# A change to a kernel

A Trainium2 kernel in Tile. Each change is traced through the code before it is run; then its result is given, and at the end why.

## The reference

~~~python
import jax, jax.numpy as jnp
from jax import lax
import numpy as np
D_MODEL = 1024
BATCH = 1
SEQ = 512
DEPTH = 2
CHUNK = 64
N_MIXERS = 2
N_LAYERS_A = (DEPTH + N_MIXERS - 1) // N_MIXERS
N_LAYERS_B = DEPTH // N_MIXERS
CONV_A_WIDTH = 31
CONV_B_WIDTH = 3
N_GROUPS = 4
EXPERTS_PER_GROUP = 8
N_EXPERTS = N_GROUPS * EXPERTS_PER_GROUP
TOP_K = 2
D_EXPERT = D_MODEL // 2
ROUTE_BLOCK = 128
ALPHA = (2.0 * DEPTH) ** 0.25
BETA = (8.0 * DEPTH) ** -0.25
LN_EPS = 1e-5
kernel_name = "hybrid_conv_hmoe_deepnorm_adaln"
def layer_norm(x, g, b):
    xf = x.astype(jnp.float32)
    mu = jnp.mean(xf, axis=-1, keepdims=True)
    var = jnp.mean(jnp.square(xf - mu), axis=-1, keepdims=True)
    y = (xf - mu) * lax.rsqrt(var + LN_EPS)
    return (y * g.astype(jnp.float32) + b.astype(jnp.float32)).astype(x.dtype)
def causal_depthwise_conv(u, w):
    k = w.shape[0]
    return lax.conv_general_dilated(
        u, w[:, None, :].astype(u.dtype), window_strides=(1,), padding=[(k - 1, 0)],
        dimension_numbers=("NWC", "WIO", "NWC"), feature_group_count=u.shape[-1])
def conformer_conv(h, w_in, b_in, w_dw, b_dw, ln_g, ln_b, w_out, b_out):
    a, g = jnp.split(h @ w_in + b_in, 2, axis=-1)
    u = a * jax.nn.sigmoid(g)
    u = causal_depthwise_conv(u, w_dw) + b_dw
    u = jax.nn.silu(layer_norm(u, ln_g, ln_b))
    return u @ w_out + b_out
def short_gated_conv(h, w_in, w_dw, w_out):
    gb, gc, v = jnp.split(h @ w_in, 3, axis=-1)
    u = causal_depthwise_conv(gc * v, w_dw)
    return (gb * u) @ w_out
def hierarchical_moe(h, w_group, b_group, w_router, b_router, w_gate, w_up, w_down):
    bsz, seq, d = h.shape
    t = bsz * seq
    xf = h.reshape(t, d)
    g_logits = (xf @ w_group + b_group).astype(jnp.float32)
    g_probs = jax.nn.softmax(g_logits, axis=-1)
    g_idx = jnp.argmax(g_logits, axis=-1).astype(jnp.int32)
    g_w = jnp.take_along_axis(g_probs, g_idx[:, None], axis=-1)
    e_logits = (xf @ w_router + b_router).astype(jnp.float32).reshape(t, N_GROUPS, EXPERTS_PER_GROUP)
    e_logits = jnp.take_along_axis(e_logits, g_idx[:, None, None], axis=1)[:, 0]
    e_probs = jax.nn.softmax(e_logits, axis=-1)
    top_p, top_e = lax.top_k(e_probs, TOP_K)
    top_p = top_p / jnp.sum(top_p, axis=-1, keepdims=True)
    weights = (g_w * top_p).reshape(-1)
    flat_e = (g_idx[:, None] * EXPERTS_PER_GROUP + top_e.astype(jnp.int32)).reshape(-1)
    n_assign = t * TOP_K
    order = jnp.argsort(flat_e)
    sorted_e = flat_e[order]
    sorted_tok = (order // TOP_K).astype(jnp.int32)
    counts = jnp.zeros((N_EXPERTS,), jnp.int32).at[flat_e].add(1)
    starts = jnp.cumsum(counts) - counts
    padded = (counts + ROUTE_BLOCK - 1) // ROUTE_BLOCK * ROUTE_BLOCK
    pad_ends = jnp.cumsum(padded)
    pad_starts = pad_ends - padded
    dest = pad_starts[sorted_e] + (jnp.arange(n_assign, dtype=jnp.int32) - starts[sorted_e])
    n_slots = n_assign + N_EXPERTS * ROUTE_BLOCK
    n_blocks = n_slots // ROUTE_BLOCK
    slot_tok = jnp.full((n_slots,), t, jnp.int32).at[dest].set(sorted_tok)
    block_start = jnp.arange(n_blocks, dtype=jnp.int32) * ROUTE_BLOCK
    block_e = jnp.minimum(jnp.sum(pad_ends[None, :] <= block_start[:, None], axis=-1), N_EXPERTS - 1)
    x_pad = jnp.concatenate([xf, jnp.zeros((1, d), xf.dtype)], axis=0)
    xb = x_pad[slot_tok].reshape(n_blocks, ROUTE_BLOCK, d)
    def expert_block(args):
        xblk, e = args
        hid = jax.nn.silu(xblk @ w_gate[e]) * (xblk @ w_up[e])
        return hid @ w_down[e]
    yb = lax.map(expert_block, (xb, block_e)).reshape(n_slots, d)
    contrib = weights[order][:, None].astype(xf.dtype) * yb[dest]
    y = jnp.zeros((t, d), xf.dtype).at[sorted_tok].add(contrib)
    return y.reshape(bsz, seq, d)
def setup_inputs(seed: int = 0) -> dict:
    key = jax.random.key(seed)
    ks = jax.random.split(key, 26)
    D, F = D_MODEL, D_EXPERT
    nrm = lambda k, shape, s: jax.random.normal(k, shape, jnp.float32) * s
    return {
        "x": nrm(ks[0], (BATCH, SEQ, D), 1.0),
        "c": nrm(ks[1], (BATCH, D), 1.0),
        "ada_w": nrm(ks[2], (DEPTH, D, 6 * D), 0.5 * D ** -0.5),
        "ada_b": nrm(ks[3], (DEPTH, 6 * D), 0.01),
        "a_w_in": nrm(ks[4], (N_LAYERS_A, D, 2 * D), D ** -0.5),
        "a_b_in": nrm(ks[5], (N_LAYERS_A, 2 * D), 0.01),
        "a_w_dw": nrm(ks[6], (N_LAYERS_A, CONV_A_WIDTH, D), CONV_A_WIDTH ** -0.5),
        "a_b_dw": nrm(ks[7], (N_LAYERS_A, D), 0.01),
        "a_ln_g": 1.0 + nrm(ks[8], (N_LAYERS_A, D), 0.01),
        "a_ln_b": nrm(ks[9], (N_LAYERS_A, D), 0.01),
        "a_w_out": nrm(ks[10], (N_LAYERS_A, D, D), BETA * D ** -0.5),
        "a_b_out": nrm(ks[11], (N_LAYERS_A, D), 0.01),
        "b_w_in": nrm(ks[12], (N_LAYERS_B, D, 3 * D), D ** -0.5),
        "b_w_dw": nrm(ks[13], (N_LAYERS_B, CONV_B_WIDTH, D), CONV_B_WIDTH ** -0.5),
        "b_w_out": nrm(ks[14], (N_LAYERS_B, D, D), BETA * D ** -0.5),
        "mix_ln_g": 1.0 + nrm(ks[15], (DEPTH, D), 0.01),
        "mix_ln_b": nrm(ks[16], (DEPTH, D), 0.01),
        "ffn_ln_g": 1.0 + nrm(ks[17], (DEPTH, D), 0.01),
        "ffn_ln_b": nrm(ks[18], (DEPTH, D), 0.01),
        "r_w_group": nrm(ks[19], (DEPTH, D, N_GROUPS), D ** -0.5),
        "r_b_group": nrm(ks[20], (DEPTH, N_GROUPS), 0.01),
        "r_w_expert": nrm(ks[21], (DEPTH, D, N_EXPERTS), D ** -0.5),
        "r_b_expert": nrm(ks[22], (DEPTH, N_EXPERTS), 0.01),
        "e_w_gate": nrm(ks[23], (DEPTH, N_EXPERTS, D, F), D ** -0.5),
        "e_w_up": nrm(ks[24], (DEPTH, N_EXPERTS, D, F), D ** -0.5),
        "e_w_down": nrm(ks[25], (DEPTH, N_EXPERTS, F, D), BETA * F ** -0.5),
    }
def reference(x, c, ada_w, ada_b, a_w_in, a_b_in, a_w_dw, a_b_dw, a_ln_g, a_ln_b, a_w_out, a_b_out,
              b_w_in, b_w_dw, b_w_out, mix_ln_g, mix_ln_b, ffn_ln_g, ffn_ln_b,
              r_w_group, r_b_group, r_w_expert, r_b_expert, e_w_gate, e_w_up, e_w_down):
    c_act = jax.nn.silu(c)
    for i in range(DEPTH):
        mods = (c_act @ ada_w[i] + ada_b[i])[:, None, :]
        sh_m, sc_m, g_m, sh_f, sc_f, g_f = jnp.split(mods, 6, axis=-1)
        h = x * (1.0 + sc_m) + sh_m
        j = i // N_MIXERS
        if i % N_MIXERS == 0:
            y = conformer_conv(h, a_w_in[j], a_b_in[j], a_w_dw[j], a_b_dw[j],
                               a_ln_g[j], a_ln_b[j], a_w_out[j], a_b_out[j])
        else:
            y = short_gated_conv(h, b_w_in[j], b_w_dw[j], b_w_out[j])
        x = layer_norm(ALPHA * x + (1.0 + g_m) * y, mix_ln_g[i], mix_ln_b[i])
        h = x * (1.0 + sc_f) + sh_f
        y = hierarchical_moe(h, r_w_group[i], r_b_group[i], r_w_expert[i], r_b_expert[i],
                             e_w_gate[i], e_w_up[i], e_w_down[i])
        x = layer_norm(ALPHA * x + (1.0 + g_f) * y, ffn_ln_g[i], ffn_ln_b[i])
    return x
_drawn_inputs = setup_inputs
def setup_inputs(seed=0):
    import zlib
    import numpy as np
    out = dict(_drawn_inputs(seed))
    spreads = {}
    factors = {'a_b_in': 7.358,
     'a_b_dw': 4.652,
     'a_ln_g': 5.368,
     'a_ln_b': 7.573,
     'a_b_out': 3.825,
     'mix_ln_b': 2.744,
     'ffn_ln_g': 2.949,
     'ffn_ln_b': 8.099,
     'r_b_group': 4.645,
     'r_b_expert': 6.759}
    for name, (base, spread) in spreads.items():
        noise = np.random.default_rng([zlib.crc32(name.encode()), seed]).standard_normal(out[name].shape)
        drawn = base * np.exp(spread * noise) if base else spread * noise
        out[name] = __import__('jax').numpy.asarray(drawn.astype(out[name].dtype))
    for name, factor in factors.items():
        out[name] = (out[name] * factor).astype(out[name].dtype)
    return out
~~~

## The kernel

This version passes the check below. Parts that the changes do not touch are left out, as marked.

~~~python
from collections import deque
from contextlib import ExitStack
from itertools import zip_longest
import concourse.bass as bass
import concourse.tile as tile
from concourse import mybir
from concourse._compat import with_exitstack
F32 = mybir.dt.float32
F32R = mybir.dt.float32r
BF = mybir.dt.bfloat16
I32 = mybir.dt.int32
AF = mybir.ActivationFunctionType
OP = mybir.AluOpType
AX = mybir.AxisListType
ET = mybir.EngineType
D = 1024
SEQ = 512
KD = 8
NQ = 4
DEPTH = 2
NE = 32
NG = 4
CAP = 64
TAPS = 31
ALPHA = (2.0 * DEPTH) ** 0.25
EPS = 1e-5
RING = 6
NW2 = 21
LAST = 3
BIG = 1e30
FAR = 4096.0
PASSES = ((2, 2), (1, 1, 1, 1), (4,), (2, 2), (3, 1), (2, 2), (4,), (2, 2), (2, 2), (3, 1), (4,), (2, 2), (2, 2),
          (2, 2), (4,), (1, 1, 1, 1))
NP = len(PASSES)
SLOTS = [n for p in PASSES for n in p]
FIRST = [sum(len(p) for p in PASSES[:g]) for g in range(NP)]
RANKS = [-2, -1] + [0] * (NE - 2)
for _r, _p in enumerate(sorted(range(2, NE), key=lambda p: (-SLOTS[p], p))):
    RANKS[_p] = _r
STEPS = (0, 2, 2, 2, 2, 1, 1, 0)
TAPS_PE = (0, 0, 0, 0, 0, 0, 0, 10)
TAPS_G = (12, 12, 12, 12, 12, 11, 11, 6)
@with_exitstack
def trunk_kernel(ctx: ExitStack, tc: tile.TileContext, x, c, ada_w, ada_b, a_w_in, a_b_in, a_w_dw, a_b_dw,
                 a_ln_g, a_ln_b, a_w_out, a_b_out, b_w_in, b_w_dw, b_w_out, mix_ln_g, mix_ln_b, ffn_ln_g,
                 ffn_ln_b, r_w_group, r_b_group, r_w_expert, r_b_expert, e_w_gate, e_w_up, e_w_down, out,
                 dbg=None, stop=None):
    nc = tc.nc
    sb = ctx.enter_context(tc.tile_pool(name="sb", bufs=1))
    pp = ctx.enter_context(tc.tile_pool(name="pp", bufs=1, space=bass.MemoryType.PSUM))
    ctx.enter_context(tc.manual_schedule())
    V, S, G, PE = nc.vector, nc.scalar, nc.gpsimd, nc.tensor
    def T(shape, dt, tag, bufs=1):
        return sb.tile(shape, dt, name=tag, tag=tag, bufs=bufs)
    def W(shape, dt=F32):
        return sb.tile(shape, dt, name="w2", tag="w2", bufs=NW2)
    def M(shape, dt=F32):
        return sb.tile(shape, dt, name="w4", tag="w4", bufs=4)
    PB = {"a": 4, "b": 2, "c": 2}
    def P(tag, shape=(128, 512)):
        return pp.tile(list(shape), F32, name="p" + tag, tag=tag, bufs=PB[tag])
    def bc(ap, shape):
        return ap.to_broadcast(shape)
    todo, have = deque(), deque()
    state = {"out": 0}
    ids = {}
    def pump(n=RING):
        while todo and state["out"] < n:
            have.append(todo.popleft()())
            state["out"] += 1
    def unit():
        return have.popleft()
    def done(n=1):
        state["out"] -= n
        pump()
    def R(shape):
        return sb.tile(shape, F32, name="ring", tag="ring", bufs=RING)
    def u_ada(i, r, kp):
        def f():
            t = R([128, 2, 2048])
            nc.sync.dma_start(t, ada_w[i, kp * 256:(kp + 1) * 256, r * 2048:(r + 1) * 2048]
                              .rearrange("(k p) n -> p k n", p=128))
            return t
        return f
    def u_ada1(i, v, kq):
        def f():
            t = R([128, 4, D])
            w = ada_w[i, kq * 512:(kq + 1) * 512, v * D:(v + 1) * D].rearrange("(k p) n -> p k n", p=128)
            for z in (slice(0, 3), slice(3, 4)) if kq else (slice(0, 4),):
                nc.sync.dma_start(t[:, z], w[:, z])
            return t
        return f
    def u_ain(q):
        def f():
            t = R([128, KD, 2, 256])
            for h in (1, 0):
                nc.sync.dma_start(t[:, :, h, :], a_w_in[0, :, h * D + q * 256:h * D + q * 256 + 256]
                                  .rearrange("(k p) n -> p k n", p=128))
            return t
        return f
    def u_bin(nb):
        def f():
            t = R([128, 3, KD, 128])
            for z, part in enumerate((1, 2, 0)):
                nc.sync.dma_start(t[:, z], b_w_in[0, :, part * D + nb * 128:part * D + nb * 128 + 128]
                                  .rearrange("(k p) n -> p k n", p=128))
            return t
        return f
    def u_out(w, h):
        def f():
            t = R([128, 4, D])
            nc.sync.dma_start(t, w[h * 512:(h + 1) * 512, :].rearrange("(k p) n -> p k n", p=128))
            return t
        return f
    def experts(i, g):
        if g == 0:
            return [slice(0, 1), slice(1, 2)]
        if (i, g) not in ids:
            ids[i, g] = [bass.ds(nc.values_load(ids[i][:1, p:p + 1], engines=[ET.SP], min_val=0, max_val=NE - 1), 1)
                         for p in range(FIRST[g], FIRST[g] + len(PASSES[g]))]
        return ids[i, g]
    def u_gu(i, g, u):
        def f():
            n = 4 // len(PASSES[g])
            t = R([128, 4 // n, n, 2, 512])
            for s, e in enumerate(experts(i, g)):
                for z, w in enumerate((e_w_gate, e_w_up)):
                    nc.sync.dma_start(t[:, s, :, z, :], w[i, e, u * n * 128:(u + 1) * n * 128, :]
                                      .rearrange("o (k p) n -> p (o k) n", p=128))
            return t
        return f
    def u_dn(i, g, u):
        def f():
            n = 4 // len(PASSES[g])
            t = R([128, 4 // n, n, D])
            for s, e in enumerate(experts(i, g)):
                nc.sync.dma_start(t[:, s], e_w_down[i, e, u * n * 128:(u + 1) * n * 128, :]
                                  .rearrange("o (k p) n -> p (o k) n", p=128))
            return t
        return f
    def q_ada(i, r):
        return [u_ada(i, r, kp) for kp in range(4)]
    todo += [u_ada1(0, 1, 0), u_ada1(0, 1, 1), u_ain(0), u_ada1(0, 0, 0), u_ada1(0, 0, 1)]
    rest = deque(q_ada(0, 1) + q_ada(0, 2) + q_ada(1, 0))
    for nb, n in enumerate(STEPS):
        todo += [u_ain(nb // 2)] if nb and nb % 2 == 0 else []
        todo += [rest.popleft() for _ in range(n)]
    for i in range(DEPTH):
        if i == 1:
            todo += [u_bin(nb) for nb in range(3)] + [u_ada1(1, 4, 0), u_ada1(1, 4, 1)] + [u_bin(nb) for nb in range(3, KD)]
        else:
            todo += list(rest)[:-1]
        todo += [u_out((a_w_out, b_w_out)[i][0], h) for h in range(2)]
        todo += [u_ada1(1, 5, 0), u_ada1(1, 5, 1)] if i else list(rest)[-1:] + q_ada(1, 1)
        for g in range(NP):
            n = len(PASSES[g])
            todo += [u_gu(i, g, u) for u in range(2 * n)] + [u_dn(i, g, u) for u in range(n)]
    rows = [W([128, 128]) for _ in range(5)]
    RC = {}
    def prow(E, t, r, ap):
        n = ap.shape[0]
        E.dma_start(rows[t][r:r + n, :], ap)
        return r + n
    r = prow(nc.sync, 0, 0, c.rearrange("o (r p) -> (o r) p", p=128))
    prow(nc.sync, 0, r, ada_b.rearrange("l (r p) -> (l r) p", p=128))
    X = T([128, NQ, D], F32, "X")
# ... lines 167 to 180 left out
    def half(q, h):
        return X[:, q, h * 512:(h + 1) * 512]
    def load_router(i):
        t = W([128, KD, NG + NE])
        S.dma_start(t[:, :, :NG], r_w_group[i].rearrange("(k p) n -> p k n", p=128))
        S.dma_start(t[:, :, NG:], r_w_expert[i].rearrange("(k p) n -> p k n", p=128))
        return t
    def fold_router(i, rw, aff, off):
        p = P("c")
        for k in range(KD):
            PE.matmul(p[:, :NG + NE], bc(off[:, k:k + 1], [128, 128]), rw[:, k, :], start=k == 0, stop=k == KD - 1)
        V.tensor_add(rb[:, i, :], rb[:, i, :], p[:, :NG + NE])
        V.tensor_mul(rw, rw, bc(aff[:, :, None], [128, KD, NG + NE]))
    IOTA = dict(allow_small_or_imprecise_dtypes=True)
    jp = W([128, 128], I32)
    G.iota(jp, pattern=[[1, 128]], base=0, channel_multiplier=-1)
    ident = T([128, 128], F32, "ident")
    V.tensor_scalar(ident, jp, 0.0, None, op0=OP.is_equal)
    before = T([128, 128], BF, "before")
    V.tensor_scalar(before, jp, 0.0, None, op0=OP.is_gt)
    ones_b = T([128, 128], BF, "ones_b")
    V.memset(ones_b, 1.0)
    mw = W([128, 128])
    V.memset(mw, 1.0 / D)
    few = T([128, 6], F32, "few")
    epst, warm, shb = few[:, 0:1], few[:, 1:2], few[:, 2:6]
    V.memset(epst, EPS)
    U = T([128, KD * SEQ], F32, "RC")
    ut = [U[:, (nb % 4) * 544:(nb % 4) * 544 + TAPS - 1 + SEQ] for nb in range(KD)]
    for nb in range(4):
        G.memset(ut[nb][:, :TAPS - 1], 0.0)
    slot = T([128, 128], F32, "slot")
    G.iota(slot, pattern=[[1, 128]], base=0, channel_multiplier=0, **IOTA)
    rev = T([128, NE], F32, "rev")
    G.iota(rev, pattern=[[-1, NE]], base=NE, channel_multiplier=0, **IOTA)
    lim = T([1, 8], F32, "lim")
    G.iota(lim, pattern=[[CAP, 8]], base=0, channel_multiplier=0, **IOTA)
    ecol = T([NE, 4], F32, "ecol")
    G.iota(ecol[:, 0:1], pattern=[[0, 1]], base=0, channel_multiplier=1, **IOTA)
    V.tensor_scalar(ecol[:, 1:2], ecol[:, 0:1], -1.0, float(NE), op0=OP.mult, op1=OP.add)
    V.tensor_scalar(ecol[:, 2:3], ecol[:, 0:1], 2.0, None, op0=OP.is_ge)
    V.tensor_scalar(ecol[:, 3:4], ecol[:, 0:1], 2.0, 0.0, op0=OP.subtract, op1=OP.min)
# ... lines 223 to 245 left out
    def columns(t, n, dst):
        p = P("b")
        PE.transpose(p[:, :n], rows[t][:n, :], ident[:n, :n])
        V.tensor_copy(dst, p[:, :n])
    def pcol(name, j, n=1):
        return colP[:, RC[name] + j:RC[name] + j + n]
    columns(0, 104, colA)
    cact = T([128, KD], F32, "cact")
    S.activation(cact, colA[:, :KD], AF.Silu)
    cw = W([128, KD, 32])
    V.tensor_copy(cw, bc(cact[:, :, None], [128, KD, 32]))
    mods = [T([128, 48], F32, f"mods{i}") for i in range(DEPTH)]
    class Ada:
        def __init__(self, i, v, tag, n=2):
            self.i, self.v, self.n, self.tag, self.k, self.p = i, v, n, tag, 0, None
        def step(self, n=1):
            for _ in range(n):
                if self.p is None:
                    self.p = P(self.tag, (128, 256 * self.n))
                w = unit()
                c = 256 * self.n
                for kk in range(4 // self.n):
                    for j in range(4):
                        PE.matmul(self.p[32 * j:32 * j + 32, :], cw[:, self.k, :], w[:, kk, j * c:(j + 1) * c],
                                  start=self.k == 0, stop=self.k == KD - 1)
                    self.k += 1
                done()
            return self
        def copy(self):
            self.s = W([128, 256 * self.n])
            S.activation(self.s, self.p, AF.Copy)
            return self
        def finish(self):
            i, s, n = self.i, self.s, 2 * self.n
            q = P(self.tag, (128, 256 * self.n))
            for b in range(n):
                PE.transpose(q[:, b * 128:(b + 1) * 128], s[:, b * 128:(b + 1) * 128], ident)
            o = self.v * 8
            z = slice(o, o + 4 * n)
            V.tensor_add(mods[i][:, z].rearrange("p (j b) -> p b j", b=n),
                         q.rearrange("p (b j r) -> p b j r", b=n, r=32)[:, :, :, 0],
                         colA[:, 8 + i * 48:][:, z].rearrange("p (j b) -> p b j", b=n))
            for v in (1, 2, 4, 5):
                if self.v <= v < self.v + self.n:
                    V.tensor_scalar(mod(i, v), mod(i, v), 1.0, None, op0=OP.add)
    def mod(i, v):
        return mods[i][:, v * 8:v * 8 + 8]
    def affine(g, b, sc, sh):
        a = T([128, KD], F32, "affA", 2)
        o = T([128, KD], F32, "affB", 2)
        V.tensor_mul(a, g, sc)
        V.tensor_mul(o, b, sc)
        V.tensor_add(o, o, sh)
        return a, o
    def row(cols, scale=1.0, tag="b"):
        res = []
        for h in range(2):
            p = P(tag)
            for b in range(4):
                PE.transpose(p[:, b * 128:(b + 1) * 128], bc(cols[:, h * 4 + b:h * 4 + b + 1], [128, 128]), ident)
            res.append(W([128, 512]))
            S.activation(res[h], p, AF.Copy, scale=scale)
        return res
    def split(hi, lo, x, E=None):
        S.activation(hi, x, AF.Copy)
        (E or V).tensor_sub(lo, x, hi.bitcast(F32))
    def mm3(p, ah, al, bh, bl, start, stop):
        PE.matmul(p, ah, bh, start=start, stop=False)
        PE.matmul(p, ah, bl, start=False, stop=False)
        PE.matmul(p, al, bh, start=False, stop=stop)
    def spread(halves, then=None, between=None):
        st = T([128, 2, 6], F32, "bst", 2)
        for h in range(2):
            V.bn_stats(st[:, h, :], halves[h])
            if between and not h:
                between()
        mv = T([128, 4], F32, "mv", 2)
        V.bn_aggr(mv[:, 0:2], st)
        if then:
            then()
        S.activation(mv[:, 2:3], mv[:, 1:2], AF.Sqrt, bias=epst, scale=1.0)
        return mv
    def invert(mv):
        V.reciprocal(mv[:, 2:3], mv[:, 2:3])
        V.tensor_scalar(mv[:, 3:4], mv[:, 0:1], mv[:, 2:3], -1.0, op0=OP.mult, op1=OP.mult)
    def ln(q, then=None):
        mv = spread([half(q, 0), half(q, 1)], then)
        invert(mv)
        for h in range(2):
            if h:
                V.tensor_scalar(half(q, h), half(q, h), mv[:, 2:3], mv[:, 3:4], op0=OP.mult, op1=OP.add)
            else:
                S.activation(half(q, h), half(q, h), AF.Identity, bias=mv[:, 3:4], scale=mv[:, 2:3])
    def to_channels(q, a, o):
        res = []
        for h in range(2):
            p = P("c", (128, 4, 128))
            t = W([128, 4, 128])
            for b in range(4):
                k = h * 4 + b
                PE.transpose(p[:, b, :], X[:, q, k * 128:(k + 1) * 128], ident)
            for b in range(4):
                k = h * 4 + b
                if h == 0:
                    S.activation(t[:, b, :], p[:, b, :], AF.Identity, bias=o[:, k:k + 1], scale=a[:, k:k + 1])
                else:
                    V.tensor_scalar(t[:, b, :], p[:, b, :], a[:, k:k + 1], o[:, k:k + 1], op0=OP.mult, op1=OP.add)
            res.append(t)
        return res
    def scale_rows(q, a, o):
        for h in range(2):
            G.tensor_mul(half(q, h), half(q, h), a[h])
            G.tensor_add(half(q, h), half(q, h), o[h])
    class Out:
        def __init__(self, grow):
            self.w, self.grow, self.ws, self.u, self.ready = [unit(), unit()], grow, {}, {}, -1
        def fold(self, k):
            self.ws[k] = []
            for h in range(2):
                z = self.w[k // 4][:, k % 4, h * 512:(h + 1) * 512]
                G.tensor_mul(z, z, self.grow[h])
                hi = W([128, 512], F32R)
                S.activation(hi, z, AF.Copy)
                self.ws[k].append((hi, W([128, 512], F32R), z))
        def low(self, k):
            self.ready = k
            for hi, lo, z in self.ws[k]:
                V.tensor_sub(lo, z, hi.bitcast(F32))
            if k % 4 == 3:
                done()
        def early(self, k, u):
            t = W([128, 512], F32R), W([128, 512], F32R)
            split(*t, u)
            self.u[k] = t
        def run(self, uT, pre, uh, ul, extra, turn, copies, logits, choose, fill):
            def u(k):
                if k not in self.u:
                    pre(k)
                    S.activation(uh[:, k, :], uT[k // 2][:, k % 2, :], AF.Copy)
            def u_low(k):
                if k not in self.u:
                    V.tensor_sub(ul[:, k, :], uT[k // 2][:, k % 2, :], uh[:, k, :].bitcast(F32))
                    self.u[k] = uh[:, k, :], ul[:, k, :]
            def prod(k, q, halves=(0, 1)):
                qs = slice(q * 128, (q + 1) * 128)
                ukh, ukl = self.u[k]
                for h in halves:
                    mm3(acc[q, h], ukh[:, qs], ukl[:, qs], *self.ws[k][h][:2], start=k == 0, stop=k == KD - 1)
# ... lines 394 to 459 left out
    def columns_of_taps():
        for t, n, dst in ((1, n1, colP), (2, 128, dwc[:, :128]), (3, 120, dwc[:, 128:]), (4, 24, dwb)):
            columns(t, n, dst)
    class Shift:
        def spread(self):
            self.c = W([128, KD, 32])
            V.tensor_copy(self.c, bc(mod(0, 0)[:, :, None], [128, KD, 32]))
        def step(self, w):
            p = P("b", (128, 128))
            for k in range(KD):
                for j in range(4):
                    PE.matmul(p[32 * j:32 * j + 32, :], self.c[:, k, :], w[:, k, j // 2, j % 2 * 128:j % 2 * 128 + 128],
                              start=k == 0, stop=k == KD - 1)
            self.s = W([128, 128])
            S.activation(self.s, p, AF.Copy)
        def finish(self):
            q = P("b", (128, 128))
            PE.transpose(q, self.s, ident)
            V.tensor_add(shb.rearrange("p (h e) -> p h e", h=2), q.rearrange("p (h e r) -> p h e r", h=2, r=32)[:, :, :, 0],
                         pcol("b_in", 0, 16).rearrange("p (h e) -> p h e", h=2)[:, :, :2])
    uT = [M([128, 2, SEQ]) for _ in range(4)]
    vt = [uT[k // 2][:, k % 2, :] for k in range(KD)]
    def conv(nb):
        u = ut[nb]
        def src(j):
            return u[:, j:j + SEQ], dwc[:, j * 8 + nb:j * 8 + nb + 1]
        ne, ng = TAPS_PE[nb], TAPS_G[nb]
# ... lines 487 to 493 left out
        if ne:
            pe = P("a")
            for j in range(ne):
                PE.matmul(pe, diag[nb][j // 4][:, j % 4, :], src(ng + j)[0], start=j == 0, stop=j == ne - 1)
        acc = [P("b"), P("b")]
        for n, j in enumerate(range(ng + ne, TAPS)):
            a, wj = src(j)
            if n == 1 and nb >= 2:
                V.scalar_tensor_tensor(acc[n], a, wj, m0, op0=OP.mult, op1=OP.subtract)
            elif n < 2:
                V.tensor_scalar(acc[n], a, wj, 0.0 if n else pcol("b_dw", nb), op0=OP.mult, op1=OP.add)
            else:
                V.scalar_tensor_tensor(acc[n % 2], a, wj, acc[n % 2], op0=OP.mult, op1=OP.add)
        if nb == KD - 1:
            V.tensor_add(vp, vp, acc[1])
            V.tensor_add(vp, vp, pe)
            V.tensor_add(vt[nb], vp, acc[0])
        else:
            t = W([128, 512])
            V.tensor_copy(t, acc[1])
            V.tensor_add(t, t, acc[0])
            if ne:
                V.tensor_add(t, t, pe)
            G.tensor_add(vt[nb], vp, t)
    diag = {}
    def build_diag(nb):
        diag[nb] = [W([128, 4, 128]) for _ in range(0, TAPS_PE[nb], 4)]
        for j in range(TAPS_PE[nb]):
            t = TAPS_G[nb] + j
            S.activation(diag[nb][j // 4][:, j % 4, :], ident, AF.Copy, scale=dwc[:, t * 8 + nb:t * 8 + nb + 1])
    def moments(k):
        sq = W([128, 512])
        S.activation(sq, vt[k], AF.Square)
        for z, src in enumerate((vt[k], sq)):
            for q in range(NQ):
                PE.matmul(pm[32 * q:32 * q + 32, z, :], mw[:, 32 * q:32 * q + 32], src[:, q * 128:(q + 1) * 128],
                          start=k == 0 and z == 0, stop=k == KD - 1 and z == 1)
    def gate(nb):
        pg, pa = pga[nb]
        b = shb if nb < 2 else pcol("b_in", 0, 16)
        sg = W([128, 512])
        S.activation(sg, pg, AF.Sigmoid, bias=b[:, 2 + nb:3 + nb] if nb < 2 else b[:, 8 + nb:9 + nb], scale=1.0)
        V.scalar_tensor_tensor(ut[nb][:, TAPS - 1:], pa, b[:, nb:nb + 1], sg, op0=OP.add, op1=OP.mult)
    first, share, pga = Ada(0, 0, "b", 1), Shift(), {}
    rounds = [Ada(0, 2, "c"), Ada(0, 4, "c"), Ada(1, 0, "c")]
    full = None
    w = None
    for nb in range(KD):
        if nb % 2 == 0:
            w = unit()
        s = slice((nb % 2) * 128, (nb % 2) * 128 + 128)
        pg, pa = pga[nb] = P("a"), P("a")
        for p, h in ((pg, 1), (pa, 0)):
            for k in range(KD):
                PE.matmul(p, w[:, k, h, s], hT[:, k, :], start=k == 0, stop=k == KD - 1)
                if nb == 1 and h:
                    if k == 1:
                        first.finish()
                        share.spread()
                    elif k == 3:
                        share.step(w)
                    elif k == 6:
                        share.finish()
                        gate(0)
                        conv(0)
            if nb == 0:
                first.step()
                if not h:
                    first.copy()
                    columns_of_taps()
            if h and full:
                full.finish()
                full = None
        if nb == 1:
# ... lines 568 to 571 left out
        if nb % 2 == 1:
            done()
        if nb == 2:
            p = P("c")
            PE.matmul(p, mw, vt[0], start=True, stop=True)
            m0 = W([128, 512])
            S.activation(m0, p, AF.Copy, scale=float(KD))
# ... lines 579 to 582 left out
        if nb == 5:
            build_diag(6)
            build_diag(7)
        if nb:
            conv(nb)
        if nb == 2:
            for k in range(2):
                V.tensor_sub(vt[k], vt[k], m0)
            pm = P("c", (128, 2, 128))
        rounds[0].step(STEPS[nb])
        if rounds[0].k == KD:
            full = rounds.pop(0).copy()
        if nb == 3:
            grow = row(mod(0, 2), tag="a")
            gbc = T([128, KD], F32, "cact")
            V.scalar_tensor_tensor(gbc, pcol("b_out", 0, 8), 1.0 / ALPHA, mod(0, 2), op0=OP.mult, op1=OP.mult)
        if nb == 4:
            gb = row(gbc, tag="a")
    pick = W([128, NQ, 128])
    G.memset(pick, 0.0)
    for q in range(NQ):
        G.memset(pick[32 * q:32 * q + 1, q, :], 1.0)
    moments(KD - 3)
    moments(KD - 2)
    rnd = rounds[0]
    moments(KD - 1)
    S.activation(warm, epst, AF.Sqrt)
    mm = W([128, 4, 128])
    S.activation(mm[:, 0], pm[:, 0], AF.Square)
# ... lines 612 to 615 left out
    V.reciprocal(mm[:, 2], mm[:, 2])
    V.scalar_tensor_tensor(mm[:, 3], mm[:, 1], -1.0, mm[:, 2], op0=OP.mult, op1=OP.mult)
    rnd.step()
    aff, off = affine(pcol("mg", 0, 8), pcol("mb", 0, 8), mod(0, 4), mod(0, 3))
    res = Out(grow)
    res.fold(0)
    rsb = [W([128, 512]) for _ in range(2)]
    for z in range(2):
        pr = P("a")
        for q in range(NQ):
            PE.matmul(pr[:, q * 128:(q + 1) * 128], pick[:, q, :], mm[:, 2 + z], start=True, stop=True)
        if z:
            V.tensor_copy(rsb[z], pr)
        else:
            S.activation(rsb[z], pr, AF.Copy)
    fold_router(0, rw, aff, off)
    rnd.step()
    def add_bias(q):
        for h in range(2):
            G.tensor_add(half(q, h), half(q, h), gb[h])
    def conv_norm(k):
        V.tensor_mul(vt[k], vt[k], rsb[0])
        V.tensor_add(vt[k], vt[k], rsb[1])
        S.activation(vt[k], vt[k], AF.Silu, bias=pcol("ln_b", k), scale=pcol("ln_g", k))
    pre = conv_norm
    for i in range(DEPTH):
        small = W([128, 512])
        def part(o, *shape):
            n = 1
            for d in shape:
                n *= d
            t = small[:, o:o + n]
            return t if len(shape) == 1 else t.rearrange("p (a b) -> p a b", a=shape[0])
        go, ge = part(144, NQ, NG), part(160, NQ, NG)
        m1, m2, w1, kk = [part(176 + 16 * n, NQ, NG) for n in range(4)]
        gm, gw, kg = [part(240 + 4 * n, NQ) for n in range(3)]
        O = T([128, NQ, NE], BF, "r_O")
        rest = T([128, NQ], F32, "rest")
        nh, nl = T([128, KD, SEQ], F32R, "RB"), T([128, KD, SEQ], F32R, "RC")
        flex = Ada(1, 5, "c", 1) if i else Ada(1, 2, "c")
        hr = {}
        def turn(q):
            hr[q] = [P("b", (128, 4, 128)) for _ in range(2)]
            for k in range(KD):
                PE.transpose(hr[q][k // 4][:, k % 4, :], X[:, q, k * 128:(k + 1) * 128], ident)
        def copies(q):
            for h in range(2):
                t = W([128, 4, 128])
                if h and q == NQ - 1:
                    V.tensor_copy(t, hr[q][h])
                else:
                    S.activation(t, hr[q][h], AF.Copy)
                hr[q][h] = t
        def logits(q):
            p = P("a")
            for k in range(KD):
                PE.matmul(p[:, :3 * (NG + NE)].rearrange("p (r n) -> p r n", r=3), hr[q][k // 4][:, k % 4, :],
                          bc(rw[:, k, None, :], [128, 3, NG + NE]), start=k == 0, stop=k == KD - 1)
            V.tensor_add(Lg[:, q, :], p[:, :NG], rb[:, i, :NG])
            V.tensor_add(Ew[:, q, :], p[:, NG:NG + NE], rb[:, i, NG:])
# ... lines 676 to 678 left out
        Fl = lambda t: t.rearrange("p a b -> p (a b)")
        def first_max(dst, m, src, kk):
            sh = list(src.shape)
            V.tensor_reduce(m, src, axis=AX.X, op=OP.max)
            yield
            V.tensor_tensor(dst, src, bc(m[:, :, None], sh), op=OP.is_equal)
            yield
            V.tensor_mul(dst, dst, bc(rev[:, None, NE - sh[2]:], sh))
            yield
            V.tensor_reduce(kk, dst, axis=AX.X, op=OP.max)
            yield
            V.tensor_tensor(dst, dst, bc(kk[:, :, None], sh), op=OP.is_equal)
        def choose():
            for _ in zip_longest(first_max(e1, Fl(m1), El, Fl(kk)), first_max(go, gm, Lg, kg)):
                pass
            V.scalar_tensor_tensor(Ew, o1, -BIG, Ew, op0=OP.mult, op1=OP.add)
            for _ in first_max(e2, Fl(m2), El, Fl(kk)):
                pass
            V.tensor_add(O, o1, o2)
            V.tensor_mul(by_group(O), by_group(O), bc(go[:, :, :, None], [128, NQ, NG, NE // NG]))
        def by_group(t):
            return t.rearrange("p q (g e) -> p q g e", g=NG)
        res.run(uT, pre, nh, nl, None if i else add_bias, turn, copies, logits, choose, flex)
        for q in range(NQ):
            qs = slice(q * 128, (q + 1) * 128)
# ... lines 704 to 716 left out
        VW = W([128, 2, NQ, NE])
        V.scalar_tensor_tensor(VW[:, 0], pos[:, :, :NE], FAR, O, op0=OP.add, op1=OP.mult)
        V.tensor_scalar(VW[:, 0], VW[:, 0], -FAR, None, op0=OP.add)
        def hits(dst, e):
            V.tensor_tensor(dst, bc(slot[:, None, :dst.shape[2]], dst.shape), bc(e[:, :, None], dst.shape),
                            op=OP.is_equal)
        def onehot(t, g, at):
            o = s = 0
            while s < len(PASSES[g]):
                n = PASSES[g].count(PASSES[g][s])
                c = 32 * PASSES[g][s]
                e = FIRST[g] + s
                sh = [128, t.shape[1], n, c]
                V.tensor_tensor(t[:, :, o:o + n * c].rearrange("p q (n c) -> p q n c", c=c),
                                bc(slot[:, None, None, :c], sh), bc(at[:, :, e:e + n, None], sh), op=OP.is_equal)
                s += n
                o += n * c
        def single(g, at, dt):
            t = W([128, NQ, 128], dt)
            onehot(t, g, at)
            return t, None
        def pair(Q, at):
            if Q == NP // 2:
                return single(NP - 1, at, F32R)
            t = [W([128, 2, 256], F32R) for _ in range(2)]
            for h in range(2):
                for j in range(2):
                    onehot(t[h][:, :, j * 128:j * 128 + 128], 2 * Q - 1 + j, at[:, 2 * h:2 * h + 2])
            return t
        def oh(Q, q, j=None):
            if ohs[Q][1] is None:
                return ohs[Q][0][:, q, :]
            r = ohs[Q][q // 2][:, q % 2, :]
            return r if j is None else r[:, j * 128:j * 128 + 128]
        def xe(Q, k, j=None):
            r = xes[Q][k // 4][:, k % 4, :]
            return r if j is None or Q % (NP // 2) == 0 else r[:, j * 128:j * 128 + 128]
# ... lines 754 to 785 left out
        def by_expert(z):
            p = P("a")
            for q in range(NQ):
                PE.transpose(p[:NE, q * 128:(q + 1) * 128], VW[:, z, q, :], ident)
            t = W([NE, 512])
            S.activation(t, p[:NE, :], AF.Copy)
            return t
        def by_place(t, tag):
            p = P("a", (128, NQ, 128))
            for q in range(NQ):
                PE.matmul(p[:, q, :NE], t[:, q * 128:(q + 1) * 128], perm, start=True, stop=True)
            d = T([128, NQ, NE], F32, tag)
            V.tensor_copy(d, p[:, :, :NE])
            return d
# ... lines 800 to 815 left out
        V.tensor_reduce(gw, ge, axis=AX.X, op=OP.add)
        V.reciprocal(gw, gw)
        V.tensor_scalar(w1, m2, 1.0, None, op0=OP.add)
# ... lines 819 to 825 left out
        def counts():
            nbs = W([1, NE + 1])
            V.tensor_reduce(nbs[:, :NE], nbf[:, 1], axis=AX.X, op=OP.add)
            V.tensor_reduce(nbs[:, NE:], nbs[:, :NE], axis=AX.X, op=OP.max)
            V.tensor_copy(nbi, nbs)
        def cmat(ohq, C=None):
            p = P("c")
            for q in range(NQ):
                PE.transpose(p[:, q * 128:(q + 1) * 128], ohq(q), ident)
            if C is None:
                C = W([128, 512], F32R)
            S.activation(C, p, AF.Copy)
            return C
        def slot_weights(ohq, e, kind):
            n = len(kind)
            p = P("c")
            for q in range(NQ):
                PE.matmul(p[:, :n], ohq(q), Wd[:, q, e:e + n], start=q == 0, stop=q == NQ - 1)
            w = T([128, 5], F32, "ws", 4)
            if n == 1:
                V.tensor_copy(w[:, 4:5], p[:, :1])
            else:
                V.scalar_tensor_tensor(w[:, :n], p[:, :n], 1.0, side[kind], op0=OP.mult, op1=OP.mult,
                                       accum_out=w[:, 4:5])
            return w[:, 4:5]
        def add_out(q, d, p):
            V.tensor_add(half(q, d), half(q, d), p)
        def combine(pend, j):
            if pend is not None:
                C, ys = pend
                q, d = divmod(j, 2)
                p = P("b")
                for z in range(2):
                    PE.matmul(p, C[:, q * 128:(q + 1) * 128], ys[d][z], start=z == 0, stop=z == 1)
                add_out(q, d, p)
        def block(e, rest, eid, tiles):
            (C, yh, yl, oh), (xa, xb), ox, wt = tiles
            t = oh.rearrange("p (q c) -> p q c", q=NQ)
# ... lines 864 to 912 left out
        def blocks(j):
            return nc.values_load(nbi[:1, j:j + 1], min_val=0, max_val=SEQ // CAP)
# ... lines 915 to 929 left out
        def residual(q, tag):
            sums[q] = [P(tag), P(tag)]
            for d in range(2):
                PE.matmul(sums[q][d], ident, half(q, d), start=True, stop=False)
        pend = None
        for g, kind in enumerate(PASSES):
# ... lines 936 to 946 left out
            for k in range(KD):
# ... lines 948 to 976 left out
                if k == 5 and g:
                    ws = slot_weights(ohq, FIRST[g], kind)
                    C = cmat(ohq)
# ... lines 980 to 985 left out
            def ahead(n):
                if Q < NP // 2:
                    first = g == max(0, 2 * Q - 1)
                    if first and n == 0:
                        xes.append([M([128, 4, 256]) if Q + 1 < NP // 2 else W([128, 4, 128]) for _ in range(2)])
                    for k0 in (2 * n,) if Q == 0 else (4 * j + 2 * n,):
                        gather(Q + 1, k0)
# ... lines 993 to 1000 left out
            for f in range(4):
# ... lines 1002 to 1010 left out
                if f % per == per - 1:
                    done()
                    if g == 0:
                        if f < per:
                            GF = row(mod(i, 5))
# ... lines 1016 to 1018 left out
                            C = cmat(ohq)
# ... lines 1020 to 1025 left out
            for d in range(2):
                V.scalar_tensor_tensor(ys[d], pd[d], ws, GF[d], op0=OP.mult, op1=OP.mult)
            for d in range(2):
                y = W([128, 512], F32R), W([128, 512], F32R)
                split(*y, ys[d])
                ys[d] = y
            pend = (C, ys)
            if j == 1 and Q + 2 <= NP // 2:
                ohs.append(pair(Q + 2, Vd))
        if dbg is not None and stop == f"moe{i}":
            for j in range(8):
                combine(pend, j)
# ... lines 1038 to 1041 left out
        def total(q):
            for d in range(2):
                for z in range(2):
                    PE.matmul(sums[q][d], C[:, q * 128:(q + 1) * 128], ys[d][z], start=False, stop=z == 1)
        if i == DEPTH - 1:
            for n in range(NQ + 1):
# ... lines 1048 to 1056 left out
                for h in range(2):
                    t = half(q, h)
                    if h == 0 or q == NQ - 1:
                        V.scalar_tensor_tensor(t, sums[q][h], mv[:, 0:1], arow[h], op0=OP.subtract, op1=OP.mult)
                        V.scalar_tensor_tensor(t, t, mv[:, 2:3], brow[h], op0=OP.mult, op1=OP.add)
                    else:
                        S.activation(t, sums[q][h], AF.Identity, bias=mv[:, 3:4], scale=mv[:, 2:3])
                        G.tensor_mul(t, t, arow[h])
                        G.tensor_add(t, t, brow[h])
                    nc.sync.dma_start(out[0, q * 128:(q + 1) * 128, h * 512:(h + 1) * 512], t)
            break
        aff, off = nxt_aff
        hh = T([128, KD, SEQ], F32R, "RB")
        hl = T([128, KD, SEQ], F32R, "RC")
        uT = [M([128, 2, SEQ]) for _ in range(4)]
        rnd = Ada(1, 4, "c", 1)
        def channels(q):
            ch[q] = to_channels(q, aff, off)
        def parts_of(q):
            qs = slice(q * 128, (q + 1) * 128)
            for h, t in enumerate(ch[q]):
                split(hh[:, 4 * h:4 * h + 4, qs], hl[:, 4 * h:4 * h + 4, qs], t, G)
        def weights(w, parts, E=None):
            res = []
            for z, h in parts:
                s = W([128, 4, 128], F32R), W([128, 4, 128], F32R)
                split(*s, w[:, z, 4 * h:4 * h + 4, :], E)
                res.append(s)
            return res
        def products(z, qs):
            for k in range(KD):
                wh, wl = ws[2 * z + k // 4]
                mm3(pw[z][:, qs], wh[:, k % 4, :], wl[:, k % 4, :], hh[:, k, qs], hl[:, k, qs], start=k == 0,
                    stop=k == KD - 1)
        parts = [(z, h) for z in range(3) for h in range(2)]
        ch, pw, ws = {}, [], []
        w = unit()
        def normalize(q):
            mv = mvs[q]
            invert(mv)
            for h in range(2):
                S.activation(half(q, h), sums[q][h], AF.Identity, bias=mv[:, 3:4], scale=mv[:, 2:3])
        def plain(z, q):
            if z == len(pw):
                pw.append(P("a"))
            for k in range(KD):
                PE.matmul(pw[z][:, q * 128:(q + 1) * 128], w[:, z, k, :], ch[q][k // 4][:, k % 4, :], start=k == 0,
                          stop=k == KD - 1)
# ... lines 1105 to 1135 left out
        plain(1, 3)
        plain(2, 3)
        done()
        for nb in range(KD):
            if nb:
                ws = nxt
                pw = [P("a") for _ in range(3)]
                for z in range(3):
                    products(z, slice(0, 512))
            if nb + 1 < KD:
                nxt = weights(unit(), parts)
                done()
            if nb == 1:
                rnd.step(2).copy()
            if nb == 1:
                arow, brow = row(pcol("fg", 0, 8), tag="b"), row(pcol("fb", 0, 8), tag="b")
                for q in range(NQ):
                    scale_rows(q, arow, brow)
            if nb == 2:
                rnd.finish()
            if nb == 3:
                grow = row(mod(1, 2), tag="c")
            if nb == KD - 2:
                rw = load_router(1)
            if nb == KD - 1:
                aff, off = affine(pcol("mg", 8, 8), pcol("mb", 8, 8), mod(1, 4), mod(1, 3))
                fold_router(1, rw, aff, off)
                res = Out(grow)
                for k in range(2):
                    res.fold(k)
                    res.low(k)
                    res.early(k, uT[0][:, k, :])
# ... lines 1168 to 1171 left out
            t = W([128, 512])
            V.tensor_scalar(t, u, dwb[:, 16 + nb:17 + nb], None, op0=OP.mult)
            for j in (1, 2):
                V.scalar_tensor_tensor(t[:, j:], u[:, :SEQ - j], dwb[:, (2 - j) * 8 + nb:(2 - j) * 8 + nb + 1], t[:, j:],
                                       op0=OP.mult, op1=OP.add)
            V.tensor_mul(uT[nb // 2][:, nb % 2, :], t, pw[2])
        pre = lambda k: None
_INS = ['x', 'c', 'ada_w', 'ada_b', 'a_w_in', 'a_b_in', 'a_w_dw', 'a_b_dw', 'a_ln_g', 'a_ln_b', 'a_w_out', 'a_b_out',
        'b_w_in', 'b_w_dw', 'b_w_out', 'mix_ln_g', 'mix_ln_b', 'ffn_ln_g', 'ffn_ln_b', 'r_w_group', 'r_b_group',
        'r_w_expert', 'r_b_expert', 'e_w_gate', 'e_w_up', 'e_w_down']
_OUTS = [((1, 512, 1024), 'float32')]
def kernel(**inputs):
# ... lines 1184 to 1190 left out
    for name in _INS:
        a = _np.ascontiguousarray(inputs[name])
        arrays[f"in_{name}_dram"] = a
        args.append(nc.dram_tensor(f"in_{name}_dram", a.shape, _mybir.dt.from_np(a.dtype), kind="ExternalInput").ap())
    for i, (shape, dtype) in enumerate(_OUTS):
        dt = _mybir.dt.from_np(_np.dtype(dtype))
        args.append(nc.dram_tensor(f"out_{i}_dram", shape, dt, kind="ExternalOutput").ap())
# ... lines 1198 to 1203 left out
~~~

## The check

Each version is built for the chip and then run in the instruction-level simulator with its race detector on. The run must end, and the outputs must be finite and agree with the reference within bounds. A version can fail by a data race, a semaphore race, a deadlock, NaN or inf, wrong values, a read of memory that it has not written, or a refusal by the build. The simulator fills memory that was never written with NaN and refuses most reads of bytes that still belong to an earlier tile. Tile gives a tile its slot at its first write; tiles of one tag take their slots in the order in which the code first writes them, while other ready work may be reordered; a deadlock over slots is found when the kernel is built. The race detector takes semaphore waits and drains, with what follows from them, as order. Queue order serves between TensorE's matmuls and transposes, except in the row-tile case below; on another engine it does not order a compute instruction's write after an earlier compute instruction's read, whatever the distance. It also counts as data races, when nothing orders them, two engines on one PSUM bank and 32-partition quadrant, reads included; two matmuls from different row tiles of one tiling mode into one bank and quadrant; and two Pool instructions in which different Q7 cores both read or both write the same 16 partitions, the cores being counted from each operand's start partition. A wait on an engine's compute instruction covers its earlier compute instructions. Most reads of SBUF or PSUM bytes last written under another tensor's name are refused, padding included.

## Change 1, to the kernel above

~~~diff
--- before.py
+++ after.py
@@ -37,7 +37,7 @@
 RANKS = [-2, -1] + [0] * (NE - 2)
 for _r, _p in enumerate(sorted(range(2, NE), key=lambda p: (-SLOTS[p], p))):
     RANKS[_p] = _r
-STEPS = (0, 2, 2, 2, 2, 1, 1, 0)
+STEPS = (0, 1, 1, 1, 1, 1, 1, 0)
 TAPS_PE = (0, 0, 0, 0, 0, 0, 0, 10)
 TAPS_G = (12, 12, 12, 12, 12, 11, 11, 6)
 @with_exitstack
@@ -141,17 +141,19 @@
     def q_ada(i, r):
         return [u_ada(i, r, kp) for kp in range(4)]
     todo += [u_ada1(0, 1, 0), u_ada1(0, 1, 1), u_ain(0), u_ada1(0, 0, 0), u_ada1(0, 0, 1)]
-    rest = deque(q_ada(0, 1) + q_ada(0, 2) + q_ada(1, 0))
+    rest = deque(q_ada(0, 1) + [u_ada1(0, v, kq) for v in (4, 5) for kq in range(2)])
     for nb, n in enumerate(STEPS):
         todo += [u_ain(nb // 2)] if nb and nb % 2 == 0 else []
         todo += [rest.popleft() for _ in range(n)]
     for i in range(DEPTH):
         if i == 1:
-            todo += [u_bin(nb) for nb in range(3)] + [u_ada1(1, 4, 0), u_ada1(1, 4, 1)] + [u_bin(nb) for nb in range(3, KD)]
+            todo += [u_bin(nb) for nb in range(2)]
+            for nb in range(2, KD):
+                todo += [u_bin(nb), u_ada1(1, 1 + nb // 2, nb % 2)]
         else:
             todo += list(rest)[:-1]
         todo += [u_out((a_w_out, b_w_out)[i][0], h) for h in range(2)]
-        todo += [u_ada1(1, 5, 0), u_ada1(1, 5, 1)] if i else list(rest)[-1:] + q_ada(1, 1)
+        todo += [u_ada1(1, 5, 0), u_ada1(1, 5, 1)] if i else list(rest)[-1:] + q_ada(1, 0)
         for g in range(NP):
             n = len(PASSES[g])
             todo += [u_gu(i, g, u) for u in range(2 * n)] + [u_dn(i, g, u) for u in range(n)]
@@ -202,6 +204,8 @@
     V.memset(ones_b, 1.0)
     mw = W([128, 128])
     V.memset(mw, 1.0 / D)
+    ones = T([128, 32], F32, "ones")
+    V.memset(ones, 1.0)
     few = T([128, 6], F32, "few")
     epst, warm, shb = few[:, 0:1], few[:, 1:2], few[:, 2:6]
     V.memset(epst, EPS)
@@ -288,6 +292,28 @@
             for v in (1, 2, 4, 5):
                 if self.v <= v < self.v + self.n:
                     V.tensor_scalar(mod(i, v), mod(i, v), 1.0, None, op0=OP.add)
+    class AdaV(Ada):
+        def __init__(self, i, v, tag, acc):
+            super().__init__(i, v, tag, 1)
+            self.acc = acc
+        def step(self):
+            w = unit()
+            for kk in range(4):
+                for h in range(2):
+                    src, a = w[:, kk, h * 512:(h + 1) * 512], self.acc[h]
+                    if self.k == 0:
+                        V.tensor_scalar(a, src, cact[:, :1], None, op0=OP.mult)
+                    else:
+                        V.scalar_tensor_tensor(a, src, cact[:, self.k:self.k + 1], a, op0=OP.mult, op1=OP.add)
+                self.k += 1
+            done()
+            return self
+        def copy(self):
+            self.p = P(self.tag, (128, 256))
+            for j in range(4):
+                PE.matmul(self.p[32 * j:32 * j + 32, :], ones, self.acc[j // 2][:, j % 2 * 256:j % 2 * 256 + 256],
+                          start=True, stop=True)
+            return super().copy()
     def mod(i, v):
         return mods[i][:, v * 8:v * 8 + 8]
     def affine(g, b, sc, sh):
@@ -535,7 +561,7 @@
         S.activation(sg, pg, AF.Sigmoid, bias=b[:, 2 + nb:3 + nb] if nb < 2 else b[:, 8 + nb:9 + nb], scale=1.0)
         V.scalar_tensor_tensor(ut[nb][:, TAPS - 1:], pa, b[:, nb:nb + 1], sg, op0=OP.add, op1=OP.mult)
     first, share, pga = Ada(0, 0, "b", 1), Shift(), {}
-    rounds = [Ada(0, 2, "c"), Ada(0, 4, "c"), Ada(1, 0, "c")]
+    rounds = [Ada(0, 2, "c"), Ada(0, 4, "c", 1), Ada(0, 5, "c", 1)]
     full = None
     w = None
     for nb in range(KD):
@@ -594,7 +620,7 @@
             full = rounds.pop(0).copy()
         if nb == 3:
             grow = row(mod(0, 2), tag="a")
-            gbc = T([128, KD], F32, "cact")
+            gbc = T([128, KD], F32, "gbc")
             V.scalar_tensor_tensor(gbc, pcol("b_out", 0, 8), 1.0 / ALPHA, mod(0, 2), op0=OP.mult, op1=OP.mult)
         if nb == 4:
             gb = row(gbc, tag="a")
@@ -652,7 +678,7 @@
         O = T([128, NQ, NE], BF, "r_O")
         rest = T([128, NQ], F32, "rest")
         nh, nl = T([128, KD, SEQ], F32R, "RB"), T([128, KD, SEQ], F32R, "RC")
-        flex = Ada(1, 5, "c", 1) if i else Ada(1, 2, "c")
+        flex = Ada(1, 5, "c", 1) if i else Ada(1, 0, "c")
         hr = {}
         def turn(q):
             hr[q] = [P("b", (128, 4, 128)) for _ in range(2)]
@@ -1069,7 +1095,6 @@
         hh = T([128, KD, SEQ], F32R, "RB")
         hl = T([128, KD, SEQ], F32R, "RC")
         uT = [M([128, 2, SEQ]) for _ in range(4)]
-        rnd = Ada(1, 4, "c", 1)
         def channels(q):
             ch[q] = to_channels(q, aff, off)
         def parts_of(q):
@@ -1145,14 +1170,16 @@
             if nb + 1 < KD:
                 nxt = weights(unit(), parts)
                 done()
-            if nb == 1:
-                rnd.step(2).copy()
+            if 0 < nb < KD - 1:
+                if nb % 2:
+                    rnd = AdaV(1, 2 + nb // 2, "c", [W([128, 512]) for _ in range(2)])
+                rnd.step()
             if nb == 1:
                 arow, brow = row(pcol("fg", 0, 8), tag="b"), row(pcol("fb", 0, 8), tag="b")
                 for q in range(NQ):
                     scale_rows(q, arow, brow)
-            if nb == 2:
-                rnd.finish()
+            if nb > 1 and nb % 2:
+                rnd.copy().finish()
             if nb == 3:
                 grow = row(mod(1, 2), tag="c")
             if nb == KD - 2:
~~~

### Trace

1. The diff, hunk by hunk.
- `STEPS` becomes (0,1,1,1,1,1,1,0): 6 ada units in the first nb loop instead of 10.
- Queue: `rest` = 4 units of `q_ada(0,1)` + 4 `u_ada1` units for vectors 4, 5; layer 0 tail gets `q_ada(1,0)`; layer 1 interleaves `u_bin(nb)` with `u_ada1(1, 1+nb//2, nb%2)`. Tag "ring", 6 slots.
- New tile `ones` [128,32], memset 1.0.
- Class `AdaV`: VectorE accumulation into two "w2" tiles, four matmuls into a "c" PSUM tile [128,256].
- `rounds` becomes Ada(0,2,n=2), Ada(0,4,n=1), Ada(0,5,n=1).
- `gbc` moves from tag "cact" to tag "gbc".
- `flex` for i=0 becomes Ada(1,0,n=2).
- `rnd = Ada(1,4,..)` removed; layer 1 loop steps, copies and finishes AdaV.

2. First nb loop: is `mod(0,2)` written before `if nb == 3: grow = row(mod(0, 2), tag="a")`?
`Ada.step` adds `4 // self.n` to `self.k` per unit. For rounds[0] = Ada(0,2,"c"), n=2, that is 2 per unit, so KD=8 needs 4 units.
Passing code: nb=1 two steps, k=4; nb=2 two steps, k=8, `full = rounds.pop(0).copy()`; at nb=3 `if h and full: full.finish()` writes `mods[0][:, 16:32]`; then `row(mod(0,2))` at the end of nb=3 reads it. This agrees with the constants.
Changed code:
- nb=1: k=2. nb=2: k=4. nb=3: k=6, so `rounds[0].k == KD` is false and `full` stays None.
- nb=3, end: `row(mod(0, 2))` is traced.
- nb=4: k=8, pop and copy.
- nb=5: `full.finish()` writes `mods[0][:, z]` with `o = self.v * 8` = 16, `z = slice(16, 32)`.
The read of columns 16..23 is traced two trips before its only Ada writer.

3. Could another line have written `mods[0][:, 16:24]` by nb=3? `first = Ada(0,0,"b",1)` finishes at nb=1, k=1: o=0, n=2, z = 0:8. The queue opens with `u_ada1(0,1,0), u_ada1(0,1,1)`, which are vector 1, z = 8:16, consumed in lines left out. The weights of vector 2 arrive only through `q_ada(0,1)`, columns 2048:4096, whose fourth unit is popped at nb=4. No complete value of vector 2 can exist at nb=3. `mods` has no printed memset: `mods = [T([128, 48], F32, f"mods{i}") ...]`. The tile has its slot from the earlier writes to columns 0:16, so the read is of unwritten columns of a live tile.
The readers are `PE.transpose(p[...], bc(cols[:, h*4+b : h*4+b+1], [128,128]), ident)` in `row`, and `V.scalar_tensor_tensor(gbc, pcol("b_out",0,8), 1.0/ALPHA, mod(0,2), ...)`. Dependencies follow trace order, so the nb=5 write is ordered after these reads, not before them. No race arises; the reads take bytes never written under `mods0`. The tag "mods0" has one tile and one slot, so those bytes are most likely fresh. The values would be NaN in `grow` and `gbc`, then in `gb` at nb=4, `Out.fold`, `add_bias` and X. The fault holds on every schedule.

4. Ring order in layer 0. Queue after the first five units: nb=1 one unit; nb=2 `u_ain(1)` + one; nb=3 one; nb=4 `u_ain(2)` + one; nb=5 one; nb=6 `u_ain(3)` + one. Consumption: `w = unit()` at even nb, then `rounds[0].step(STEPS[nb])`. The order agrees. Six of eight `rest` units are used: four [128,2,2048] by Ada(0,2), two [128,4,1024] by Ada(0,4,n=1), which takes 4 k per unit with c=256. Ada(0,4) steps at nb=5, 6, is copied at nb=6, finished at nb=7. `affine(..., mod(0,4), mod(0,3))` comes after the loop, with vector 3 written at nb=5 and vector 4 at nb=7. Both precede it.

5. Tail of layer 0. `list(rest)[:-1]` is one unit (vector 5, kq 0), taken by the first `rnd.step()`; `Out(grow)` takes two `u_out`; the second `rnd.step()` takes vector 5, kq 1; k reaches 8. The passing code left 12−10 = 2 units here also. The copy and finish of this `rnd` are in lines left out. `flex = Ada(1,0,"c")` takes the four `q_ada(1,0)` units, shape as before. `nxt_aff` needs vectors 0, 1 of layer 1; its lines are left out.

6. PSUM tag "c", 2 slots. `pm` is traced at nb=2 but takes a slot at its first write in `moments`, whose early calls lie in lines 579 to 582, left out. Ada(0,2).p is now live nb=1..4, freed by its copy at nb=4. The m0 tile at nb=2 takes the second slot briefly. At nb=5 `finish` takes q while Ada(0,2).p is already copied, then Ada(0,4).p follows. At most `pm` plus one Ada tile is live in the printed lines. No slot cycle shows.

7. Layer 1 ring order. Queue: bin0, bin1, bin2, ada(2,0), bin3, ada(2,1), bin4, ada(3,0), bin5, ada(3,1), bin6, ada(4,0), bin7, ada(4,1), out, out. Consumption: bin0 before the loop; nb=0 bin1; nb=1 bin2, then AdaV(1,2) step; nb=2 bin3, step; nb=3 bin4, new AdaV(1, 2+1=3) step. This matches through nb=6: bin7, ada(4,1).

8. Which object does `rnd.copy().finish()` meet? At nb=3 the lines `if nb % 2: rnd = AdaV(...)`, `rnd.step()` come before `if nb > 1 and nb % 2: rnd.copy().finish()`. So `rnd` is already AdaV(1,3) with k=4, half summed. AdaV(1,2), complete at nb=2, is dropped without a copy.
- nb=3: writes `mods[1][:, 24:32]` from 4 of 8 k blocks.
- nb=3: `grow = row(mod(1, 2), tag="c")` reads `mods[1][:, 16:24]`; the old writer `Ada(1,2,"c")` as `flex` is gone, and no new one finishes vector 2.
- nb=5: AdaV(1,4) at k=4 finished, half summed.
- nb=7: no new object; AdaV(1,4) finished in full, which repairs vector 4 only.
A second unwritten read, and a wrong vector 3 behind it.

9. Operands and space. `gbc` left the tag of `cact`, and the late `cact[:, k:k+1]` reads are valid. `ones` [128,32] as stationary operand with a [128,256] moving operand writes one quadrant per matmul, `start=True, stop=True`, all 128 rows, so no row tiles are mixed. New SBUF is 128 + 32 bytes per partition; the total cannot be formed from the printed lines. Two more live "w2" tiles in the layer 1 loop, beside 12 + 12 weight tiles in turnover, `arow`/`brow` and `grow`, press on the 21 slots; a build-time slot deadlock is possible, though lines 1168 to 1171 are left out and old `ws` tiles free after `products`, before `nxt` is needed in full.

10. Weighing. Certain on every schedule, first in the run: the transposes and the `gbc` instruction at nb=3 of layer 0 read `mods[0][:, 16:24]` before `finish` at nb=5 (steps 2, 3). Certain, later: the read of `mods[1][:, 16:24]` and the half-summed vector 3 (step 8). Possible only, but earlier if real: a "w2" slot deadlock or a space refusal at the build (step 9). The version is expected to fail. The first fault is a read of memory never written; it may surface as NaN passing through the transposes, but the read itself comes first, so the forecast is the unwritten read.

Verdict before the run: it reads memory that it has not written, or goes out of bounds (chance of passing: 2 in 100).

### Result

The version produced NaN or inf.

~~~text
NonfiniteError: pa_823 has 65536 nan elements, 100%
~~~

## Trying a fix

Steps 2 and 3 found it: `pa_823`, 65536 = 128 x 512 elements, fits a tag "a" tile of `row(mod(0, 2), tag="a")`. The readers must move past `finish` at nb=5. Step 8's slip in layer 1 needs `copy().finish()` at even nb, before `rnd` is replaced.

~~~diff
--- before.py
+++ after.py
@@ -619,9 +619,9 @@
         if rounds[0].k == KD:
             full = rounds.pop(0).copy()
-        if nb == 3:
+        if nb == 5:
             grow = row(mod(0, 2), tag="a")
             gbc = T([128, KD], F32, "gbc")
             V.scalar_tensor_tensor(gbc, pcol("b_out", 0, 8), 1.0 / ALPHA, mod(0, 2), op0=OP.mult, op1=OP.mult)
-        if nb == 4:
+        if nb == 6:
             gb = row(gbc, tag="a")
     pick = W([128, NQ, 128])
@@ -1179,5 +1179,5 @@
                 for q in range(NQ):
                     scale_rows(q, arow, brow)
-            if nb > 1 and nb % 2:
+            if nb > 1 and nb % 2 == 0:
                 rnd.copy().finish()
             if nb == 3:
~~~

Layer 0 now reads vector 2 after its `finish` at nb=5, and `grow` and `gb` exist before `Out(grow)` and `add_bias`. In layer 1 vectors 2, 3 and 4 finish with k=8 at nb=2, 4 and 6, ahead of their printed readers. Slot counts in "w2" and "c" hardly change. The remaining risk is left-out code: where the last layer 0 round and `flex` are finished, against `mod(0, 5)` and `nxt_aff`. A pass is likely. Chance of passing: 82 in 100.

The patched version passed the check.

The run confirms that the patched version builds and agrees with the reference; it was not run on a chip. The patch cures the fault and keeps all of the change. It gives up two trips of lead for `grow`, `gbc` and `gb` in layer 0. The layer 1 hunk mends the other place, and no run tested it alone. The doubt about `mod(0, 5)` and `nxt_aff` rested on left-out lines, and the pass settles it for this check.

## Why change 1 failed

The deciding rule is from the code: `finish` must precede the readers of its `mods` columns, since dependencies follow trace order. Before the change the old `STEPS` protected `if nb == 3`: two units each at nb=1 and nb=2 let `finish` run early in nb=3. In layer 1 `rnd` is the only name of the sum, so `rnd.copy().finish()` must be called on the complete sum before `rnd` is rebound.

A chip would be harmed too (not run): the gate would come from leftover SBUF bytes.

The trace in hindsight. Steps 2 and 3 found the cause and predicted NaN in `grow`. Step 10 misnamed the report: "the read itself comes first, so the forecast is the unwritten read". The read was not refused; through the PE transposes of `row` the never-written bytes passed as NaN, and NaN was what the check reported. The counts in steps 2, 4, 7 and 8 hold on recount.

Step 3 guessed "most likely fresh", which the NaN supports. Steps 5, 6 and 9 rested partly on left-out lines. The failing version was built and ran as far as the NaN, so the build doubts of steps 9 and 10 did not come true; step 6 had found no slot cycle. The fault of step 8 likely was not reached and was not run alone; the patched version removes it.

To carry over. When a change alters how many weight units an accumulation takes per loop trip, recount the trip of its `finish` and compare it with every reader pinned to a fixed trip number. An early read of never-written columns of a live tile, when it is made by a PE transpose as in `row`, shows in the simulator as NaN downstream where no earlier tile has written those bytes.
